# A change to a kernel

A Trainium2 kernel in raw Bass. Each change is traced through the code before it is run; then its result is given, and at the end why.

## The inputs

From the reference program:

~~~python
D_MODEL = 1024
BATCH = 1
SEQ = 256
DEPTH = 2
N_MIXERS = 2
N_ATTN_LAYERS = (DEPTH + 1) // 2
N_GDN_LAYERS = DEPTH // 2
D_FF = 2816
NORM_EPS = 1e-6
ATTN_Q_HEADS = 16
ATTN_KV_HEADS = 4
ATTN_HEAD_DIM = 64
ATTN_GROUP = ATTN_Q_HEADS // ATTN_KV_HEADS
WINDOW = 128
ATTN_BLOCK = 128
ROPE_DIM = ATTN_HEAD_DIM // 4
ROPE_THETA = 500000.0
ATTN_Q_W = ATTN_Q_HEADS * ATTN_HEAD_DIM
ATTN_KV_W = ATTN_KV_HEADS * ATTN_HEAD_DIM
ATTN_IN = ATTN_Q_W + 2 * ATTN_KV_W
GDN_HEADS = 8
GDN_DK = 128
GDN_DV = 128
GDN_CONV = 4
GDN_CHUNK = 64
GDN_QK_W = GDN_HEADS * GDN_DK
GDN_V_W = GDN_HEADS * GDN_DV
GDN_CONV_W = 2 * GDN_QK_W + GDN_V_W
GDN_IN = GDN_CONV_W + GDN_V_W + 2 * GDN_HEADS
kernel_name = "hybrid_swa_sink_gdn_macaron"
_drawn_inputs = setup_inputs
def setup_inputs(seed: int = 0) -> dict:
    key = jax.random.key(seed)
    ks = jax.random.split(key, 24)
    f32 = jnp.float32
    def nrm(k, shape, fan_in):
        return jax.random.normal(k, shape, f32) * (fan_in ** -0.5)
    def gain(k, shape):
        return 1.0 + 0.05 * jax.random.normal(k, shape, f32)
    x = jax.random.normal(ks[0], (BATCH, SEQ, D_MODEL), f32)
    positions = (jnp.arange(SEQ, dtype=jnp.int32)[None, :]
                 + jax.random.randint(ks[1], (BATCH, 1), 0, 4096, dtype=jnp.int32))
    dt = jnp.exp(jax.random.uniform(ks[17], (N_GDN_LAYERS, GDN_HEADS), f32, np.log(1e-3), np.log(1e-1)))
    return {
        "x": x,
        "positions": positions,
        "ffn1_norm": gain(ks[2], (DEPTH, D_MODEL)),
        "ffn1_w_gate_up": nrm(ks[3], (DEPTH, D_MODEL, 2 * D_FF), D_MODEL),
        "ffn1_w_down": nrm(ks[4], (DEPTH, D_FF, D_MODEL), D_FF),
        "mix_norm": gain(ks[5], (DEPTH, D_MODEL)),
        "ffn2_norm": gain(ks[6], (DEPTH, D_MODEL)),
        "ffn2_w_gate_up": nrm(ks[7], (DEPTH, D_MODEL, 2 * D_FF), D_MODEL),
        "ffn2_w_down": nrm(ks[8], (DEPTH, D_FF, D_MODEL), D_FF),
        "attn_w_in": nrm(ks[9], (N_ATTN_LAYERS, D_MODEL, ATTN_IN), D_MODEL),
        "attn_b_in": 0.02 * jax.random.normal(ks[10], (N_ATTN_LAYERS, ATTN_IN), f32),
        "attn_sinks": jax.random.normal(ks[11], (N_ATTN_LAYERS, ATTN_Q_HEADS), f32),
        "attn_w_out": nrm(ks[12], (N_ATTN_LAYERS, ATTN_Q_W, D_MODEL), ATTN_Q_W),
        "attn_b_out": 0.02 * jax.random.normal(ks[13], (N_ATTN_LAYERS, D_MODEL), f32),
        "gdn_w_in": nrm(ks[14], (N_GDN_LAYERS, D_MODEL, GDN_IN), D_MODEL),
        "gdn_conv_w": nrm(ks[15], (N_GDN_LAYERS, GDN_CONV, GDN_CONV_W), GDN_CONV),
        "gdn_A_log": jnp.log(jax.random.uniform(ks[16], (N_GDN_LAYERS, GDN_HEADS), f32, 1.0, 16.0)),
        "gdn_dt_bias": dt + jnp.log(-jnp.expm1(-dt)),
        "gdn_norm_w": gain(ks[18], (N_GDN_LAYERS, GDN_DV)),
        "gdn_w_out": nrm(ks[19], (N_GDN_LAYERS, GDN_V_W, D_MODEL), GDN_V_W),
        "final_norm": gain(ks[20], (D_MODEL,)),
    }
def setup_inputs(seed=0):
    import zlib
    import numpy as np
    out = dict(_drawn_inputs(seed))
    spreads = {}
    factors = {'gdn_norm_w': 2.681}
    for name, (base, spread) in spreads.items():
        noise = np.random.default_rng([zlib.crc32(name.encode()), seed]).standard_normal(out[name].shape)
        drawn = base * np.exp(spread * noise) if base else spread * noise
        out[name] = __import__('jax').numpy.asarray(drawn.astype(out[name].dtype))
    for name, factor in factors.items():
        out[name] = (out[name] * factor).astype(out[name].dtype)
    return out
~~~

## The kernel

This version passes the check below. Parts that the changes do not touch are left out, as marked.

~~~python
from contextlib import ExitStack
import numpy as np
import concourse.bass as bass
from concourse import mybir
ALU = mybir.AluOpType
ACT = mybir.ActivationFunctionType
F32 = mybir.dt.float32
F32R = mybir.dt.float32r
I32 = mybir.dt.int32
AX = mybir.AxisListType.X
P = 128
D = 1024
SEQ = 256
TT = SEQ // P
# ... lines 15 to 19 left out
BANK = 512
UNIT = 2048
RING = 4
HQ, HKV, DH = 16, 4, 64
PAIRS = HQ // 2
# ... lines 25 to 34 left out
FFN_UNITS = GU_UNITS + DOWN_UNITS
ATT_IN_UNITS, OUT_UNITS = 6, D // (2 * P)
GDN_IN_UNITS = 4 * NG * 2
U_FFN = [0] * 4
U_FFN[0] = 0
U_ATT = U_FFN[0] + FFN_UNITS
# ... lines 41 to 47 left out
E_FFN, E_ATT, E_GDN = [0, 2, 3, 5], 1, 4
GDN_COLS = [part * D + g * HG * DK for g in range(NG) for part in range(4)]
ATT_COLS = [D, 0, BANK]
A_LOADS = G_LOADS = 4
GATE_G = 7
NORM_ROWS, CONV_ROWS = 2 * 3 * KT, CONV * 3 * D // P
def norm_col(e, kt):
    return (e % 3) * 2 * KT + (e // 3) * KT + kt
def quarters(e):
    if e in (E_GDN, 6):
        return [(t, half) for t in range(TT) for half in range(2)]
    return [(t, half) for half in range(2) for t in range(TT)]
RSTD_FFN, RSTD_ATT, RSTD_GDN, RSTD_FINAL = [1, 3, 4, 7], 2, 4, 7
# ... lines 61 to 71 stand in the diff
U_BANK, O_BANK, W_BANK, S_BANK, QS_BANK = [2, 0], [7, 3], 3, 6, 1
RHO, RK = 12, 13
FILLS_G = 14
TWO_PI = 2 * np.pi
# ... lines 76 to 79 left out
def build(nc, x, positions, ffn1_norm, ffn1_w_gate_up, ffn1_w_down, mix_norm, ffn2_norm,
# ... lines 81 to 83 left out
    with ctx:
        def sb(name, shape, dt=F32, where=ctx):
            return where.enter_context(nc.sbuf_tensor(name, shape, dt))
        def sem(name):
            return ctx.enter_context(nc.semaphore(name))
        x_sb = sb("x_sb", [P, TT, D])
        xT_hi = sb("xT_hi", [P, KT, SEQ], F32R)
        xT_lo = sb("xT_lo", [P, KT, SEQ], F32R)
# ... lines 92 to 103 stand in the diff
        with ExitStack() as ffn_mem:
            hT_hi = sb("hT_hi", [P, DFF // P * SEQ], F32R, ffn_mem)
            hT_lo = sb("hT_lo", [P, DFF // P * SEQ], F32R, ffn_mem)
# ... lines 107 to 113 stand in the diff
            b_in = sb("b_in", [P, 3 * BANK], F32, att_mem)
            b_out = sb("b_out", [P, D], F32, att_mem)
            sink = sb("sink", [P, HQ], F32, att_mem)
            nsink = sb("nsink", [P, HQ], F32, att_mem)
# ... lines 118 to 127 stand in the diff
            sm_off = sb("sm_off", [P, TT * PAIRS, 2], F32, att_mem)
            sm_sink = sb("sm_sink", [P, TT * PAIRS, 2], F32, att_mem)
            sm_sum = sb("sm_sum", [P, TT * PAIRS, 2], F32, att_mem)
            sm_total = sb("sm_total", [P, TT * PAIRS, 2], F32, att_mem)
            sm_inv = sb("sm_inv", [P, TT * PAIRS, 2], F32, att_mem)
            pos_i = sb("pos_i", [P, TT], I32, att_mem)
            pos_f = sb("pos_f", [P, TT], F32, att_mem)
            invf = sb("invf", [P, 8, ROT], F32, att_mem)
            ang = sb("ang", [P, 2, TT, 8 * ROT], F32, att_mem)
            turns = sb("turns", [P, 2, TT, 8 * ROT], F32, att_mem)
            sincos = sb("sincos", [P, 2, TT, 8, ROT], F32, att_mem)
            rot = [sb(f"rot{i}", [P, 8, ROT], F32, att_mem) for i in range(4)]
        with ExitStack() as gdn_mem:
# ... lines 141 to 145 left out
            cT = [sb(f"{n}_T", [P, HG, SEQ], F32, gdn_mem) for n in "qkv"]
# ... lines 147 to 150 left out
            lower = sb("lower", [P, P], F32, gdn_mem)
            upper = sb("upper", [P, P], F32, gdn_mem)
            ones = sb("ones", [P, P], F32, gdn_mem)
            level = {b: sb(f"level{b}", [P, P], F32, gdn_mem) for b in [1] + LEVELS}
# ... lines 155 to 161 stand in the diff
                ba_T = sb("ba_T", [P, SEQ], F32, early)
            with ExitStack() as late:
                gU = sb("gU", [P, TT, HG, P], F32, late)
                Lm = [sb(f"Lm{t}", [P, HG, P], F32, late) for t in range(TT)]
# ... lines 166 to 169 left out
        bank = [ctx.enter_context(nc.psum_tensor(f"bank{i}", [P, BANK], F32)) for i in range(8)]
        ENTER_BANKS = [4, 2]
# ... lines 172 to 177 left out
        split_ready = sem("split_ready")
        unit_done = sem("unit_done")
        x_loaded = [sem(f"x_loaded{t}") for t in range(TT)]
        rows_loaded = sem("rows_loaded")
        conv_loaded = sem("conv_loaded")
        ident_ready = sem("ident_ready")
        cols_psum = sem("cols_psum")
# ... lines 185 to 191 stand in the diff
        ssq_ready = sem("ssq_ready")
        inv_ready = sem("inv_ready")
        rstd_ready = sem("rstd_ready")
        vec_step = sem("vec_step")
# ... lines 196 to 212 left out
        k_rot = sem("k_rot")
        v_both = sem("v_both")
        q_rot = sem("q_rot")
        a_fill = sem("a_fill")
        a_evac = sem("a_evac")
# ... lines 218 to 222 left out
        pv_done = sem("pv_done")
        o_hi_ready = sem("o_hi_ready")
        o_lo_ready = sem("o_lo_ready")
# ... lines 226 to 289 left out
        def _(sp):
            def load(u0, i, src):
                if u0 >= RING or looped(i):
                    sp.wait_ge(split_ready, u0 - RING + 1 + 4 * i)
                for half in range(2):
                    dst, s = src(half)
                    sp.dma_start(dst(w_raw[u0 % RING]), s).then_inc(raw_loaded[u0 % RING], 16)
# ... lines 297 to 336 left out
            for t in range(TT):
                sp.wait_ge(y_ready, t + 1)
                sp.dma_start(out[0, t * P:(t + 1) * P, :], y_sb[:, t, :]).then_inc(out_stored, 16)
            sp.wait_ge(out_stored, 16 * TT)
        @block.gpsimd
        def _(pool):
# ... lines 343 to 350 left out
            pool.wait_ge(unit_done, U_ATT)
# ... lines 352 to 361 left out
            def rotate(v, t, heads):
                r1, r2 = v[:, :, 0:ROT], v[:, :, ROT:2 * ROT]
                sin, cos = sincos[:, 0, t, 0:heads, :], sincos[:, 1, t, 0:heads, :]
                m = [r[:, 0:heads, :] for r in rot]
                pool.tensor_tensor(m[0], r1, cos, ALU.mult)
                pool.tensor_tensor(m[1], r2, sin, ALU.mult)
                pool.tensor_tensor(m[2], r2, cos, ALU.mult)
                after(pool.tensor_tensor(m[3], r1, sin, ALU.mult))
                pool.tensor_tensor(r1, m[0], m[1], ALU.subtract)
                return pool.tensor_tensor(r2, m[2], m[3], ALU.add)
            pool.wait_ge(rope_ready, 1)
            for t in range(TT):
                pool.wait_ge(k_row, t + 1)
                after(rotate(k_pad[t][:, :, 0, 0:DH], t, HKV))
                pool.tensor_copy(k_pad[t][:, :, 1, DH:P], k_pad[t][:, :, 0, 0:DH]).then_inc(k_rot, 1)
                pool.wait_ge(v_row, t + 1)
                pool.tensor_copy(v_pad[t][:, :, 1, DH:P], v_pad[t][:, :, 0, 0:DH]).then_inc(v_both, 1)
# ... lines 379 to 385 stand in the diff
            for t in range(TT):
                pool.wait_ge(xT_psum, 4 * E_ATT + 4)
                pool.wait_ge(ssq_ready, TT * (E_ATT + 1))
                pool.tensor_tensor(x_sb[:, t, :], x_sb[:, t, :], b_out[:], ALU.add).then_inc(bias_added, 1)
            pool.wait_ge(unit_done, U_GDN)
# ... lines 391 to 436 left out
        def _(act):
            steps = [0]
            def split_hi(u0, i=0):
                act.wait_ge(raw_loaded[u0 % RING], raw_wait(u0, i))
                if u0 >= RING:
                    act.wait_ge(unit_done, u0 - RING + 1 + 4 * i)
                act.activation(w_hi[u0 % RING][:], w_raw[u0 % RING][:], ACT.Copy).then_inc(hi_ready, 1)
            def square(e, t, src, junk):
                act.activation(junk, src, ACT.Square, accum_out=ssq[:, t:t + 1]).then_inc(ssq_ready, 1)
            def root(n, cols=slice(0, TT)):
                act.wait_ge(inv_ready, n)
                act.activation(rstd[:, cols], inv_ms[:, cols], ACT.Sqrt).then_inc(rstd_ready, 1)
            def enter_hi(e, ns=range(4)):
                for n in ns:
                    t, half = quarters(e)[n]
                    act.wait_ge(xT_psum, 4 * e + n + 1)
                    for j in range(4):
                        kt = 4 * half + j
                        z = act.activation(xT_hi[:, kt, t * P:(t + 1) * P],
                                           bank[ENTER_BANKS[t] + half][:, j * P:(j + 1) * P], ACT.Copy,
                                           scale=norm_cols[:, norm_col(e, kt):norm_col(e, kt) + 1])
                    z.then_inc(xT_hi_ready, 1)
            def hT_hi_part(f, j, i):
                act.wait_ge(hT_psum, NCH * f + j + 1 + 2 * i)
                act.activation(hT_hi[:, bass.ds((j + 2 * i) * BANK, BANK)], bank[4 + j % 2][:],
                               ACT.Copy).then_inc(hT_hi_ready, 1)
            def gate_chunk(f, j, i, before):
                u, c = U_FFN[f] + 2 * j, NCH * f + j
                act.wait_ge(unit_done, u + 2 + 4 * i)
                for t in range(TT):
                    if c >= 2 or looped(i):
                        act.wait_ge(h_ready, 2 * (c - 2) + t + 1 + 4 * i)
                    act.activation(silu_g[j % 2][:, t, :], bank[gu_banks(j)[t]][:, 0:FC], ACT.Silu,
                                   scale=rstd[:, t:t + 1]).then_inc(silu_ready, 1)
# ... lines 471 to 474 left out
            def ffn(f):
# ... lines 476 to 489 left out
                if f == 0:
                    act.wait_ge(cols_psum, 2)
                    act.activation(conv_cols[:], bank[5][:, 0:CONV_ROWS], ACT.Copy).then_inc(conv_cols_ready, 1)
# ... lines 493 to 496 left out
                for d in range(DOWN_UNITS - 1):
                    if u + GU_UNITS + d + RING < U_END:
                        split_hi(u + GU_UNITS + d + RING)
                    if d == 0:
                        hT_hi_part(f, NCH - 1, 0)
            for t in range(TT):
                act.dma_start(x_sb[:, t, :], x[0, t * P:(t + 1) * P, :]).then_inc(x_loaded[t], 16)
            act.dma_start(conv_rows[:],
                          gdn_conv_w[0].rearrange("j (t p) -> (j t) p", p=P)).then_inc(conv_loaded, 16)
            act.wait_ge(cols_psum, 1)
            act.activation(norm_cols[:], bank[0][:, 0:NORM_ROWS], ACT.Copy).then_inc(cols_ready, 1)
# ... lines 508 to 522 stand in the diff
            act.activation(sincos[:].rearrange("p s t h r -> p (s t h r)"),
                           ang[:].rearrange("p s t a -> p (s t a)"), ACT.Sin).then_inc(rope_ready, 1)
            def att_evac(f, dst, src):
                act.wait_ge(a_fill, f + 1)
                act.activation(dst, src, ACT.Copy).then_inc(a_evac, 1)
            split_hi(U_ATT + 4)
            split_hi(U_ATT + 5)
            for f in range(4):
                t, half = f // 2, f % 2
# ... lines 532 to 582 stand in the diff
            act.activation(wba_hi[:, :, 0:2 * GH], wba[:], ACT.Copy).then_inc(wba_hi_ready, 1)
            def conv(g, part):
                n = 4 * g + part
                act.wait_ge(unit_done, U_GDN + 2 * n + 2)
                for b in range(2):
                    for h in (2 * b, 2 * b + 1):
                        col = (CONV - 1) * 24 + part * 8 + HG * g + h
                        z = act.activation(cT[part][:, h, :], bank[CONV_BANKS[part][b]][:, (h % 2) * SEQ:(h % 2 + 1) * SEQ],
                                           ACT.Copy, scale=conv_cols[:, col:col + 1])
                    z.then_inc(conv_first, 1)
                split_hi(U_GDN + 2 * n + 4)
# ... lines 594 to 603 left out
            def g_copy(g, f, dst):
                act.wait_ge(g_fill, FILLS_G * g + f + 1)
                act.activation(dst, bank[4 + f % 2][:].rearrange("p (h n) -> p h n", h=HG),
                               ACT.Copy).then_inc(g_evac_act, 1)
            def copy(ready, value, dst, b, signal):
                act.wait_ge(ready, value)
                act.activation(dst, bank[b][:].rearrange("p (h n) -> p h n", h=HG), ACT.Copy).then_inc(signal, 1)
            for g in range(NG):
                conv(g, 0)
                if g == 0:
                    act.wait_ge(ba_psum, 1)
                    act.activation(ba_T[:], bank[6][:, 0:SEQ], ACT.Copy).then_inc(ba_ready, 1)
# ... lines 616 to 633 left out
                act.wait_ge(unit_done, U_GDN + 2 * n + 2)
# ... lines 635 to 661 left out
                for t in range(TT):
                    act.wait_ge(g_fill, FILLS_G * g + 12 + t + 1)
                    act.activation(g_oT_hi[:, HG * g:HG * (g + 1), t * P:(t + 1) * P],
                                   bank[4 + t][:].rearrange("p (h n) -> p h n", h=HG),
                                   ACT.Copy).then_inc(o_hi_ready, 1)
            for d in range(OUT_UNITS - 1):
                split_hi(U_GDN_OUT + d + RING)
            act.wait_ge(unit_done, U_FFN[3])
# ... lines 670 to 672 left out
            for t in range(TT):
                act.wait_ge(resid_ready, 4 * 5 + 2 * t + 2)
# ... lines 675 to 677 left out
        def _(dve):
# ... lines 679 to 683 left out
            def split_lo(u0, i=0):
                dve.wait_ge(hi_ready, u0 + 1 + 4 * i)
                dve.tensor_tensor(w_lo[u0 % RING][:], w_raw[u0 % RING][:], w_hi[u0 % RING][:].bitcast(F32),
                                  ALU.subtract).then_inc(split_ready, 1)
            def residual(e, n, factor):
                t, half = quarters(e)[n]
                if n < 3:
                    dve.wait_ge(acc_done, 3 * (e - 1) + n + 1)
                else:
                    dve.wait_ge(unit_done, RESIDUAL_UNIT[e - 1])
                dve.scalar_tensor_tensor(x_sb[:, t, half * BANK:(half + 1) * BANK], bank[ACC[t][half]][:],
                                         factor, x_sb[:, t, half * BANK:(half + 1) * BANK],
                                         ALU.mult, ALU.add).then_inc(resid_ready, 1)
            def enter_lo(e, n):
                t, half = quarters(e)[n]
                dve.wait_ge(xT_hi_ready, 4 * e + n + 1)
                for j in range(4):
                    kt = 4 * half + j
# ... lines 702 to 705 left out
                z.then_inc(xT_lo_ready, 1)
# ... lines 707 to 710 left out
            def hT_lo_part(f, j, i):
                dve.wait_ge(hT_hi_ready, NCH * f + j + 1 + 2 * i)
                at = bass.ds((j + 2 * i) * BANK, BANK)
                dve.tensor_tensor(hT_lo[:, at], bank[4 + j % 2][:], hT_hi[:, at].bitcast(F32),
                                  ALU.subtract).then_inc(hT_lo_ready, 1)
            def gate_chunk(f, j, i, before):
                u, c = U_FFN[f] + 2 * j, NCH * f + j
                for t in range(TT):
# ... lines 719 to 721 left out
                    dve.scalar_tensor_tensor(h_row[j % 2][:, t, :], bank[gu_banks(j)[t]][:, FC:2 * FC],
                                             rstd[:, t:t + 1], silu_g[j % 2][:, t, :],
                                             ALU.mult, ALU.mult).then_inc(h_ready, 1)
                split_lo(u + 4, i)
                if before:
                    hT_lo_part(f, j - 1, i)
                split_lo(u + 5, i)
            def enter(e, factor, scaled=False):
                if scaled:
                    for t in range(TT):
                        for half in range(2):
# ... lines 733 to 742 stand in the diff
                else:
                    if e:
                        for n in range(3):
# ... lines 746 to 748 left out
                    if e == 0:
                        split_lo(1)
# ... lines 751 to 794 left out
            dve.wait_ge(unit_done, U_ATT + 2)
            dve.wait_ge(a_zero, 1)
            dve.wait_ge(rstd_ready, RSTD_ATT)
            for t in range(TT):
                for dst, col, signal in ((k_pad, 0, k_row), (v_pad, HKV * DH, v_row)):
                    dve.scalar_tensor_tensor(
                        dst[t][:, :, 0, 0:DH], bank[ATT_BANKS[0][t]][:, col:col + HKV * DH].rearrange(
                            "p (h d) -> p h d", d=DH), rstd[:, t:t + 1],
                        b_in[:, D + col:D + col + HKV * DH].rearrange("p (h d) -> p h d", d=DH),
# ... lines 804 to 827 stand in the diff
                    dve.wait_ge(score_read, s + 1)
                    after(dve.tensor_reduce(sm_max[:, s, :], pr, AX, ALU.max))
                    after(dve.scalar_tensor_tensor(sm_nmax[:, s, :], sm_max[:, s, :], -1.0,
# ... lines 831 to 837 stand in the diff
                    dve.wait_ge(exp_done, i + 1)
# ... lines 839 to 855 stand in the diff
            ffn(1, 1.0)
            ffn(2, 0.5)
            dve.wait_ge(conv_cols_ready, 1)
            enter(E_GDN, 0.5, scaled=True)
            split_lo(U_GDN + RING - 1)
            dve.wait_ge(wba_hi_ready, 1)
            dve.tensor_tensor(wba_lo[:, :, 0:2 * GH], wba[:], wba_hi[:, :, 0:2 * GH].bitcast(F32),
                              ALU.subtract).then_inc(wba_ready, 1)
            def conv(g, part):
                n = 4 * g + part
                for shift in range(1, CONV):
                    for h in range(HG):
# ... lines 868 to 870 left out
                        src = bank[CONV_BANKS[part][h // 2]]
# ... lines 872 to 885 left out
            for g in range(NG):
# ... lines 887 to 962 left out
                for n, b in enumerate(LEVELS):
# ... lines 964 to 968 left out
                    for t in range(TT):
                        if n < nl - 1:
                            dve.wait_ge(Z_psum, TT * ((nl - 1) * g + n) + t + 1)
                            dve.tensor_tensor(X[t][:].rearrange("p h n -> p (h n)"),
                                              X[t][:].rearrange("p h n -> p (h n)"), bank[Z_BANK[t]][:],
                                              ALU.subtract).then_inc(X_ready, 1)
                        dve.wait_ge(ZT_psum, TT * (nl * g + n) + t + 1)
                        dve.tensor_tensor(XT[t][:].rearrange("p h n -> p (h n)"),
                                          XT[t][:].rearrange("p h n -> p (h n)"), bank[ZT_BANK[t]][:],
                                          ALU.subtract).then_inc(XT_ready, 1)
# ... lines 979 to 1003 left out
                for t in range(TT):
                    dve.wait_ge(o_hi_ready, 4 + TT * g + t + 1)
                    dst = slice(t * P, (t + 1) * P)
                    dve.tensor_tensor(g_oT_lo[:, HG * g:HG * (g + 1), dst],
                                      bank[4 + t][:].rearrange("p (h n) -> p h n", h=HG),
                                      g_oT_hi[:, HG * g:HG * (g + 1), dst].bitcast(F32),
                                      ALU.subtract).then_inc(o_lo_ready, 1)
# ... lines 1011 to 1022 left out
        def _(pe):
            def products(out_ap, a, b, start, stop, **kw):
                pe.matmul(out_ap, a[0], b[0], start=start, stop=False, **kw)
                pe.matmul(out_ap, a[0], b[1], start=False, stop=False, **kw)
                return pe.matmul(out_ap, a[1], b[0], start=False, stop=stop, **kw)
            def xT(kt, t):
                at = slice(t * P, (t + 1) * P)
                return xT_hi[:, kt, at], xT_lo[:, kt, at]
            def ring(u0, at):
# ... lines 1032 to 1048 stand in the diff
                for t in range(TT):
                    if e is not None:
                        pe.wait_ge(xT_lo_ready, 4 * e + quarters(e).index((t, kh)) + 1)
                    for j in range(4):
                        z = products(bank[banks[t]][:], xT(4 * kh + j, t), ring(u0, slice(j * BANK, (j + 1) * BANK)),
                                     start=(kh == 0 and j == 0), stop=(kh == 1 and j == 3))
                    if t == TT - 1:
                        z.then_inc(unit_done, 1)
                    if e is not None and kh == 0:
# ... lines 1058 to 1072 left out
            def out_unit(u0, d, n, operand, ready, e):
                pe.wait_ge(split_ready, u0 + d + 1)
                for m, (t, half) in enumerate(quarters(e)):
                    ready(2 * d, t)
                    for j in range(2):
                        kt = 2 * d + j
# ... lines 1079 to 1081 left out
                    if m == 3:
                        z.then_inc(unit_done, 1)
# ... lines 1084 to 1091 left out
            def hT(kt, t):
                at = slice(kt * SEQ + t * P, kt * SEQ + (t + 1) * P)
                return hT_hi[:, at], hT_lo[:, at]
            def ffn(f, e_next):
                gate_chunk(f, 0, 0)
                if f == 0:
                    pe.wait_ge(conv_loaded, 16)
                    pe.transpose(bank[5][:, 0:CONV_ROWS], conv_rows[:],
                                 ident[0:CONV_ROWS, 0:CONV_ROWS]).then_inc(cols_psum, 1)
# ... lines 1101 to 1106 left out
                for d in range(DOWN_UNITS):
                    out_unit(U_FFN[f] + GU_UNITS, d, DOWN_UNITS, hT,
                             lambda kt, t: pe.wait_ge(hT_lo_ready, NCH * f + kt // 2 + 1), e_next)
# ... lines 1110 to 1113 left out
            pe.transpose(bank[0][:, 0:NORM_ROWS], norm_rows[:], ident[0:NORM_ROWS, 0:NORM_ROWS]).then_inc(cols_psum, 1)
            for n in range(2):
                enter(0, n)
            ffn(0, E_ATT)
            def a_bank(f):
                if f >= 2:
                    pe.wait_ge(a_evac, f - 1)
                return bank[4 + f % 2]
            def a_fill4(f, sources):
                b = a_bank(f)
# ... lines 1124 to 1171 stand in the diff
                                              start=(m == 0), stop=(m == 3))
                        z.then_inc(pv_done, 1)
            def att_o(kt, t):
                at = slice(t * P, (t + 1) * P)
# ... lines 1176 to 1182 stand in the diff
                t = f % 2
                if f < 2:
                    if g:
                        pe.wait_ge(o_lo_ready, 4 + TT * (g - 1) + t + 1)
# ... lines 1187 to 1191 left out
                    pe.wait_ge(g_evac_act, 8 * g + 2 + (f - 8) + 1)
                for h in range(HG):
                    z = pe.transpose(bank[4 + t][:, h * P:(h + 1) * P], source(t, h), ident[:])
                z.then_inc(g_fill, 1)
# ... lines 1196 to 1202 stand in the diff
                        z = products(bank[banks[h // 2]][:, (h % 2) * SEQ:(h % 2 + 1) * SEQ],
                                     ring(u0, slice(j * BANK + h * P, j * BANK + (h + 1) * P)),
                                     (xT_hi[:, kt, :], xT_lo[:, kt, :]),
                                     start=(kt == 0 and h % 2 == 0), stop=(kt == KT - 1),
                                     skip_group_check=True)
                z.then_inc(unit_done, 1)
# ... lines 1209 to 1213 left out
            nl = len(LEVELS)
            for g in range(NG):
                u = U_GDN + 8 * g
                tile = [slice(t * P, (t + 1) * P) for t in range(TT)]
# ... lines 1218 to 1224 stand in the diff
                        z = products(bank[6][:, 0:SEQ], (wba_hi[:, kt, :], wba_lo[:, kt, :]),
                                     (xT_hi[:, kt, :], xT_lo[:, kt, :]), start=(kt == 0), stop=(kt == KT - 1))
                    z.then_inc(ba_psum, 1)
                channel_unit(u + 2, 0, CONV_BANKS[1])
                if g == 0:
                    pe.wait_ge(ba_ready, 1)
                    for t in range(TT):
                        z = pe.transpose(bank[7][:, tile[t]], ba_T[:, tile[t]], ident[:])
                    z.then_inc(dec_psum, 1)
                channel_unit(u + 3, 1, CONV_BANKS[1])
# ... lines 1235 to 1313 left out
            def gdn_o(kt, t):
                at = slice(t * P, (t + 1) * P)
                return g_oT_hi[:, kt, at], g_oT_lo[:, kt, at]
            for d in range(OUT_UNITS):
                out_unit(U_GDN_OUT, d, OUT_UNITS, gdn_o,
                         lambda kt, t: pe.wait_ge(o_lo_ready, 4 + TT * (kt // HG) + t + 1), E_FFN[3])
# ... lines 1320 to 1338 left out
~~~

## The check

Each version is built for the chip and then run in the instruction-level simulator with its race detector on. The run must end, and the outputs must be finite and agree with the reference within bounds. A version can fail by a data race, a semaphore race, a deadlock, NaN or inf, wrong values, a read of memory that it has not written, or a refusal by the build. The simulator fills memory that was never written with NaN and refuses most reads of bytes that still belong to an earlier tile.

## Change 1, to the kernel above

~~~diff
--- before.py
+++ after.py
@@ -61,11 +61,21 @@
 RESIDUAL_UNIT = [U_ATT, U_FFN[1], U_FFN[2], U_GDN, U_FFN[3], U_END]
 PHASE_UNIT = [U_FFN[0], U_ATT, U_FFN[1], U_FFN[2], U_GDN, U_FFN[3]]
 ATT_BANKS = [(6, 7), (0, 1), (2, 3)]
-ITEMS = [(t, p) for t in range(TT) for p in range(PAIRS)]
-FILLS = [(0, (2 * n, 2 * n + 1)) for n in range(HKV)] + [(1, (PAIRS + p,)) for p in range(PAIRS)]
-ITEM_FILL = [n for n, (_, items) in enumerate(FILLS) for _ in items]
-OT_STEP = [PAIRS + 3, 2 * PAIRS + 2]
-OT_PV = [(HKV // 2, HKV), (HKV + PAIRS // 2, HKV + PAIRS)]
+HALF_PAIRS = PAIRS // 2
+ITEMS = [(t, p) for c in range(2) for t in range(TT) for p in range(c * HALF_PAIRS, (c + 1) * HALF_PAIRS)]
+FILLS = [f for i in range(0, len(ITEMS), 2)
+         for f in ([(i, i + 1)] if ITEMS[i][0] == 0 else [(i,), (i + 1,)])]
+ITEM_FILL = [n for n, items in enumerate(FILLS) for _ in items]
+STEPS = len(ITEMS) + 3
+PROBS = 6
+Q_BIAS_STEP, Q_STEP = 4, 5
+FIRST_FILLS = 6
+Q_FILL = FIRST_FILLS + sum(items[-1] + 2 <= Q_STEP for items in FILLS)
+FILL_NO = [FIRST_FILLS + n + (2 if items[-1] + 2 > Q_STEP else 0) for n, items in enumerate(FILLS)]
+OUTS = [(c, t) for c in range(2) for t in range(TT)]
+OUT_LAST = [max(i for i, (t1, p) in enumerate(ITEMS) if t1 == t and p // HALF_PAIRS == c) for c, t in OUTS]
+OUT_PV = [ITEM_FILL[i] + 1 for i in OUT_LAST]
+OUT_STEP = [i + 4 for i in OUT_LAST]
 CONV_BANKS = [(0, 1), (2, 3), (6, 7)]
 R_BANK, KK_BANK, QK_BANK = [2, 3], [6, 0], [7, 1]
 Y_BANK, Z_BANK, ZT_BANK = [2, 3], [6, 0], [7, 1]
@@ -92,12 +102,14 @@
         w_raw = [sb(f"w_raw{i}", [P, UNIT]) for i in range(RING)]
         w_hi = [sb(f"w_hi{i}", [P, UNIT], F32R) for i in range(RING)]
         w_lo = [sb(f"w_lo{i}", [P, UNIT], F32R) for i in range(RING)]
+        y_sb = sb("y_sb", [P, TT, D])
         ident = sb("ident", [P, P])
         norm_rows = sb("norm_rows", [NORM_ROWS, P])
         norm_cols = sb("norm_cols", [P, NORM_ROWS])
         conv_rows = sb("conv_rows", [CONV_ROWS, P])
         conv_cols = sb("conv_cols", [P, CONV_ROWS])
         ssq = sb("ssq", [P, TT])
+        diag_rstd = sb("diag_rstd", [P, TT, P])
         mean_sq = sb("mean_sq", [P, TT])
         inv_ms = sb("inv_ms", [P, TT])
         rstd = sb("rstd", [P, TT])
@@ -107,7 +119,6 @@
             silu_g = [sb(f"silu_g{i}", [P, TT, FC], F32, ffn_mem) for i in range(2)]
             h_row = [sb(f"h_row{i}", [P, TT, FC], F32, ffn_mem) for i in range(2)]
             final_w = sb("final_w", [P, D], F32, ffn_mem)
-            y_sb = sb("y_sb", [P, TT, D], F32, ffn_mem)
         with ExitStack() as att_mem:
             a_oT_hi = sb("a_oT_hi", [P, KT, SEQ], F32R, att_mem)
             a_oT_lo = sb("a_oT_lo", [P, KT, SEQ], F32R, att_mem)
@@ -118,10 +129,9 @@
             k_pad = [sb(f"k_pad{t}", [P, HKV, 2, P], F32, att_mem) for t in range(TT)]
             v_pad = [sb(f"v_pad{t}", [P, HKV, 2, P], F32, att_mem) for t in range(TT)]
             kzT = sb("kzT", [P, HKV, 2, SEQ], F32, att_mem)
-            q_row = sb("q_row", [P, 2, TT, BANK], F32, att_mem)
             qT = sb("qT", [P, PAIRS, SEQ], F32, att_mem)
             score_mask = sb("score_mask", [P, 2, P], F32, att_mem)
-            prob = [sb(f"prob{i}", [P, 2, SEQ], F32, att_mem) for i in range(3)]
+            prob = [sb(f"prob{i}", [P, 2, SEQ], F32, att_mem) for i in range(PROBS)]
             probT = [sb(f"probT{i}", [P, BANK], F32, att_mem) for i in range(2)]
             sm_max = sb("sm_max", [P, TT * PAIRS, 2], F32, att_mem)
             sm_nmax = sb("sm_nmax", [P, TT * PAIRS, 2], F32, att_mem)
@@ -155,7 +165,6 @@
             AqkT = [sb(f"AqkT{t}", [P, HG, P], F32, gdn_mem) for t in range(TT)]
             sc = sb("sc", [P, 14, TT, HG], F32, gdn_mem)
             with ExitStack() as early:
-                xs = sb("xs", [P, TT, D], F32, early)
                 wba = sb("wba", [P, KT, 2 * GH], F32, early)
                 wba_hi = sb("wba_hi", [P, KT, P], F32R, early)
                 wba_lo = sb("wba_lo", [P, KT, P], F32R, early)
@@ -185,7 +194,7 @@
         cols_ready = sem("cols_ready")
         conv_cols_ready = sem("conv_cols_ready")
         resid_ready = sem("resid_ready")
-        xs_ready = sem("xs_ready")
+        diag_ready = sem("diag_ready")
         xT_psum = sem("xT_psum")
         xT_hi_ready = sem("xT_hi_ready")
         xT_lo_ready = sem("xT_lo_ready")
@@ -379,7 +388,7 @@
             for c in range(2):
                 for t in range(TT):
                     pool.wait_ge(q_biased, 2 * c + t + 1)
-                    rotate(q_row[:, c, t, :].rearrange("p (h d) -> p h d", d=DH), t,
+                    rotate(y_sb[:, t, c * BANK:(c + 1) * BANK].rearrange("p (h d) -> p h d", d=DH), t,
                            BANK // DH).then_inc(q_rot, 1)
                     pool.wait_ge(q_rot, 2 * c + t + 1)
             pool.wait_ge(a_loaded, 16 * A_LOADS)
@@ -508,15 +517,15 @@
             act.wait_ge(cols_ready, 1)
             split_hi(0)
             ffn(0)
+            enter_hi(E_ATT)
             act.wait_ge(unit_done, U_ATT)
             act.dma_start(b_in[:], attn_b_in[0:1, :].broadcast_to([P, 3 * BANK])).then_inc(a_loaded, 16)
             act.dma_start(b_out[:], attn_b_out[0:1, :].broadcast_to([P, D])).then_inc(a_loaded, 16)
             act.dma_start(sink[:], attn_sinks[0:1, :].broadcast_to([P, HQ])).then_inc(a_loaded, 16)
             act.dma_start(pos_i[:], positions.rearrange("o (t p) -> p (o t)", p=P),
                           allow_slow_non_contiguous=True).then_inc(a_loaded, 16)
-            enter_hi(E_ATT)
             for t in range(TT):
-                square(E_ATT, t, x_sb[:, t, :], q_row[:, t].rearrange("p t n -> p (t n)"))
+                square(E_ATT, t, x_sb[:, t, :], y_sb[:, t, :])
             split_hi(U_ATT + RING - 1)
             root(RSTD_ATT)
             act.wait_ge(angle_ready, 1)
@@ -532,51 +541,51 @@
                 att_evac(f, kzT[:, 2 * half:2 * half + 2, :, t * P:(t + 1) * P],
                          bank[4 + f % 2][:].rearrange("p (k e n) -> p k e n", k=2, e=2))
             split_hi(U_ATT + 6)
-            split_hi(U_ATT + 7)
-            for f in range(4, 8):
-                c, t = (f - 4) // 2, f % 2
-                att_evac(f, qT[:, 4 * c:4 * c + 4, t * P:(t + 1) * P],
-                         bank[4 + f % 2][:].rearrange("p (k n) -> p k n", k=4))
-                if f == 5:
-                    split_hi(U_ATT + 8)
-                    split_hi(U_ATT + 9)
-            for s in range(len(ITEMS) + 3):
+            def q_evac(c, f0):
+                for t in range(TT):
+                    att_evac(f0 + t, qT[:, 4 * c:4 * c + 4, t * P:(t + 1) * P],
+                             bank[4 + (f0 + t) % 2][:].rearrange("p (k n) -> p k n", k=4))
+            q_evac(0, 4)
+            for s in range(STEPS + 1):
                 if s < len(ITEMS):
                     t, p = ITEMS[s]
                     keys = (t + 1) * P
-                    pr = prob[s % 3]
+                    pr = prob[s % PROBS]
                     act.wait_ge(max_ready, s + 1)
                     for h in range(2):
                         act.activation(pr[:, h, 0:keys], pr[:, h, 0:keys], ACT.Exp,
                                        bias=sm_nmax[:, s, h:h + 1], accum_out=sm_sum[:, s, h:h + 1])
                     act.activation(sm_sink[:, s, :], sm_off[:, s, :], ACT.Exp).then_inc(exp_done, 1)
-                for n, (t, items) in enumerate(FILLS):
+                for n, items in enumerate(FILLS):
                     if items[-1] == s - 2:
                         if n >= 2:
                             act.wait_ge(pv_done, n - 1)
-                        att_evac(8 + n, probT[n % 2][:], bank[4 + n % 2][:])
-                for t in range(TT):
-                    if s == OT_STEP[t]:
-                        for half in range(2):
-                            act.wait_ge(pv_done, OT_PV[t][half])
-                            act.activation(a_oT_hi[:, 4 * half:4 * half + 4, t * P:(t + 1) * P],
-                                           bank[2 * t + half][:].rearrange("p (k n) -> p k n", k=4),
-                                           ACT.Copy).then_inc(o_hi_ready, 1)
+                        att_evac(FILL_NO[n], probT[n % 2][:], bank[4 + FILL_NO[n] % 2][:])
+                if s == Q_STEP:
+                    q_evac(1, Q_FILL)
+                for n, (c, t) in enumerate(OUTS):
+                    if s == OUT_STEP[n]:
+                        act.wait_ge(pv_done, OUT_PV[n])
+                        act.activation(a_oT_hi[:, 4 * c:4 * c + 4, t * P:(t + 1) * P],
+                                       bank[2 * c + t][:].rearrange("p (k n) -> p k n", k=4),
+                                       ACT.Copy).then_inc(o_hi_ready, 1)
+            for n in range(7, 10):
+                split_hi(U_ATT + n)
             for d in range(OUT_UNITS - 1):
                 split_hi(U_ATT_OUT + d + RING)
             ffn(1)
             ffn(2)
+            for t in range(TT):
+                act.wait_ge(resid_ready, 4 * (E_GDN - 1) + 2 * t + 2)
+                square(E_GDN, t, x_sb[:, t, :], y_sb[:, t, :])
+                root(RSTD_GDN + t + 1, slice(t, t + 1))
+            enter_hi(E_GDN)
             act.wait_ge(unit_done, U_GDN)
             act.dma_start(wba[:], gdn_w_in[0].rearrange("(t p) n -> p t n", p=P)[:, :, 4 * D:4 * D + 2 * GH]
                           ).then_inc(g_loaded, 16)
             act.dma_start(head_vec[:, 0, :], gdn_A_log[0:1, :].broadcast_to([P, GH])).then_inc(g_loaded, 16)
             act.dma_start(head_vec[:, 1, :], gdn_dt_bias[0:1, :].broadcast_to([P, GH])).then_inc(g_loaded, 16)
             act.dma_start(norm_w[:], gdn_norm_w[0:1, :].broadcast_to([P, DK])).then_inc(g_loaded, 16)
-            for t in range(TT):
-                act.wait_ge(resid_ready, 4 * (E_GDN - 1) + 2 * t + 2)
-                square(E_GDN, t, x_sb[:, t, :], xs[:, t, :])
-                root(RSTD_GDN + t + 1, slice(t, t + 1))
-            enter_hi(E_GDN)
             split_hi(U_GDN + RING - 1)
             act.wait_ge(wba_zero, 1)
             act.wait_ge(g_loaded, 16 * G_LOADS)
@@ -733,10 +742,8 @@
                             residual(e, 2 * t + half, factor)
                         inverse_rms(TT * e + t + 1, slice(t, t + 1))
                         dve.wait_ge(rstd_ready, RSTD_GDN + t + 1)
-                        for half in range(2):
-                            at = slice(half * BANK, (half + 1) * BANK)
-                            dve.tensor_scalar(xs[:, t, at], x_sb[:, t, at], rstd[:, t:t + 1], None,
-                                              ALU.mult).then_inc(xs_ready, 1)
+                        dve.tensor_scalar(diag_rstd[:, t, :], ident[:], rstd[:, t:t + 1], None,
+                                          ALU.mult).then_inc(diag_ready, 1)
                     for n in range(4):
                         enter_lo(e, n)
                     split_lo(PHASE_UNIT[e] + 2)
@@ -804,24 +811,24 @@
                         ALU.mult, ALU.add).then_inc(signal, 1)
             split_lo(U_ATT + 4)
             split_lo(U_ATT + 5)
-            for c in range(2):
+            def q_bias(c):
                 dve.wait_ge(unit_done, U_ATT + 4 + 2 * c)
                 for t in range(TT):
-                    dve.scalar_tensor_tensor(q_row[:, c, t, :], bank[ATT_BANKS[1 + c][t]][:], rstd[:, t:t + 1],
+                    dve.scalar_tensor_tensor(y_sb[:, t, c * BANK:(c + 1) * BANK], bank[ATT_BANKS[1 + c][t]][:], rstd[:, t:t + 1],
                                              b_in[:, c * BANK:(c + 1) * BANK], ALU.mult,
                                              ALU.add).then_inc(q_biased, 1)
-                split_lo(U_ATT + 6 + 2 * c)
-                split_lo(U_ATT + 7 + 2 * c)
+            q_bias(0)
+            split_lo(U_ATT + 6)
             dve.wait_ge(a_mask, 1)
-            for s in range(len(ITEMS) + 1):
+            for s in range(STEPS + 1):
                 if s < len(ITEMS):
                     t, p = ITEMS[s]
                     keys = (t + 1) * P
-                    pr = prob[s % 3][:, :, 0:keys]
+                    pr = prob[s % PROBS][:, :, 0:keys]
                     mask = score_mask[:, 1, :] if t == 0 else score_mask[:].rearrange("p b k -> p (b k)")
                     dve.wait_ge(score_done, s + 1)
-                    if s >= 3:
-                        dve.wait_ge(a_fill, 8 + ITEM_FILL[s - 3] + 1)
+                    if s >= PROBS:
+                        dve.wait_ge(a_fill, FILL_NO[ITEM_FILL[s - PROBS]] + 1)
                     dve.scalar_tensor_tensor(pr, bank[6 + s % 2][:, 0:2 * keys].rearrange("p (h k) -> p h k", h=2),
                                              DH ** -0.5, mask.unsqueeze(1).broadcast_to([P, 2, keys]),
                                              ALU.mult, ALU.add).then_inc(score_read, 1)
@@ -831,7 +838,7 @@
                                                    nsink[:, 2 * p:2 * p + 2], ALU.mult, ALU.min))
                     dve.tensor_tensor(sm_off[:, s, :], sink[:, 2 * p:2 * p + 2], sm_nmax[:, s, :],
                                       ALU.add).then_inc(max_ready, 1)
-                if s:
+                if 0 < s <= len(ITEMS):
                     i = s - 1
                     t, p = ITEMS[i]
                     keys = (t + 1) * P
@@ -839,17 +846,21 @@
                     after(dve.tensor_tensor(sm_total[:, i, :], sm_sum[:, i, :], sm_sink[:, i, :], ALU.add))
                     after(dve.reciprocal(sm_inv[:, i, :], sm_total[:, i, :]))
                     for h in range(2):
-                        z = dve.tensor_scalar(prob[i % 3][:, h, 0:keys], prob[i % 3][:, h, 0:keys],
+                        z = dve.tensor_scalar(prob[i % PROBS][:, h, 0:keys], prob[i % PROBS][:, h, 0:keys],
                                               sm_inv[:, i, h:h + 1], None, ALU.mult)
                     z.then_inc(prob_ready, 1)
-            for t in range(TT):
-                for half in range(2):
-                    dve.wait_ge(o_hi_ready, 2 * t + half + 1)
-                    dst = slice(t * P, (t + 1) * P)
-                    dve.tensor_tensor(a_oT_lo[:, 4 * half:4 * half + 4, dst],
-                                      bank[2 * t + half][:].rearrange("p (k n) -> p k n", k=4),
-                                      a_oT_hi[:, 4 * half:4 * half + 4, dst].bitcast(F32),
-                                      ALU.subtract).then_inc(o_lo_ready, 1)
+                if s == Q_BIAS_STEP:
+                    q_bias(1)
+                for n, (c, t) in enumerate(OUTS):
+                    if s == OUT_STEP[n]:
+                        dve.wait_ge(o_hi_ready, n + 1)
+                        dst = slice(t * P, (t + 1) * P)
+                        dve.tensor_tensor(a_oT_lo[:, 4 * c:4 * c + 4, dst],
+                                          bank[2 * c + t][:].rearrange("p (k n) -> p k n", k=4),
+                                          a_oT_hi[:, 4 * c:4 * c + 4, dst].bitcast(F32),
+                                          ALU.subtract).then_inc(o_lo_ready, 1)
+            for n in range(7, 10):
+                split_lo(U_ATT + n)
             for d in range(OUT_UNITS - 2):
                 split_lo(U_ATT_OUT + d + RING)
             dve.wait_ge(bias_added, TT)
@@ -1032,17 +1043,20 @@
                 return w_hi[u0 % RING][:, at], w_lo[u0 % RING][:, at]
             def enter(e, n):
                 t, half = quarters(e)[n]
-                src = xs if e == E_GDN else x_sb
                 if e == 0:
                     pe.wait_ge(x_loaded[t], 16)
                 elif e == E_GDN:
-                    pe.wait_ge(xs_ready, n + 1)
+                    pe.wait_ge(diag_ready, t + 1)
                 else:
                     pe.wait_ge(resid_ready, 4 * (e - 1) + n + 1)
                 for j in range(4):
                     kt = 4 * half + j
-                    z = pe.transpose(bank[ENTER_BANKS[t] + half][:, j * P:(j + 1) * P],
-                                     src[:, t, kt * P:(kt + 1) * P], ident[:])
+                    dst = bank[ENTER_BANKS[t] + half][:, j * P:(j + 1) * P]
+                    src = x_sb[:, t, kt * P:(kt + 1) * P]
+                    if e == E_GDN:
+                        z = pe.matmul(dst, src, diag_rstd[:, t, :], start=True, stop=True)
+                    else:
+                        z = pe.transpose(dst, src, ident[:])
                 z.then_inc(xT_psum, 1)
             def in_unit(u0, i, kh, banks, e=None):
                 pe.wait_ge(split_ready, u0 + 1 + 4 * i)
@@ -1124,48 +1138,67 @@
                 for n, s in enumerate(sources):
                     z = pe.transpose(b[:, n * P:(n + 1) * P], s, ident[:])
                 z.then_inc(a_fill, 1)
-            for n in range(3):
+            def q_part(ms):
+                for m in ms:
+                    kh, t, j = m // 8, m // 4 % 2, m % 4
+                    if m % 8 == 0:
+                        pe.wait_ge(split_ready, U_ATT + 4 + kh + 1)
+                    z = products(bank[ATT_BANKS[2][t]][:], xT(4 * kh + j, t),
+                                 ring(U_ATT + 4 + kh, slice(j * BANK, (j + 1) * BANK)),
+                                 start=(kh == 0 and j == 0), stop=(kh == 1 and j == 3))
+                    if m % 8 == 7:
+                        z.then_inc(unit_done, 1)
+            def q_fills(c, f):
+                for t in range(TT):
+                    pe.wait_ge(q_rot, 2 * c + t + 1)
+                    a_fill4(f + t, [y_sb[:, t, c * BANK + m * P:c * BANK + (m + 1) * P] for m in range(4)])
+            for n in range(2):
                 for kh in range(2):
                     in_unit(U_ATT + 2 * n + kh, 0, kh, ATT_BANKS[n], E_ATT if n == 0 else None)
-                if n == 1:
-                    for t in range(TT):
-                        pe.wait_ge(k_rot, t + 1)
-                        for half in range(2):
-                            a_fill4(2 * t + half, [k_pad[t][:, 2 * half + m // 2, m % 2, :] for m in range(4)])
-            for c in range(2):
-                for t in range(TT):
-                    pe.wait_ge(q_rot, 2 * c + t + 1)
-                    a_fill4(4 + 2 * c + t, [q_row[:, c, t, m * P:(m + 1) * P] for m in range(4)])
+            for t in range(TT):
+                pe.wait_ge(k_rot, t + 1)
+                for half in range(2):
+                    a_fill4(2 * t + half, [k_pad[t][:, 2 * half + m // 2, m % 2, :] for m in range(4)])
+                q_part(range(4 * t, 4 * t + 4))
+            q_fills(0, 4)
+            q_part(range(8, 10))
             pe.wait_ge(v_both, TT)
-            for s in range(len(ITEMS) + 3):
+            for s in range(STEPS):
                 if s < len(ITEMS):
                     t, p = ITEMS[s]
-                    pe.wait_ge(a_evac, 6 if p < 4 else 8)
+                    pe.wait_ge(a_evac, FIRST_FILLS if p < HALF_PAIRS else Q_FILL + 2)
                     if s >= 2:
                         pe.wait_ge(score_read, s - 1)
                     keys = (t + 1) * P
                     pe.matmul(bank[6 + s % 2][:, 0:2 * keys].rearrange("p (h k) -> p h k", h=2),
                               qT[:, p, t * P:(t + 1) * P], kzT[:, p // 2, :, 0:keys],
                               start=True, stop=True).then_inc(score_done, 1)
-                for n, (t, items) in enumerate(FILLS):
+                if s < 3:
+                    q_part(range(10 + 2 * s, 12 + 2 * s))
+                for n, items in enumerate(FILLS):
+                    t, p = ITEMS[items[0]]
                     if items[-1] == s - 2:
                         pe.wait_ge(prob_ready, items[-1] + 1)
                         if t == 0:
-                            a_fill4(8 + n, [prob[i % 3][:, h, 0:P] for h in range(2) for i in items])
+                            a_fill4(FILL_NO[n], [prob[i % PROBS][:, h, 0:P] for h in range(2) for i in items])
                         else:
-                            a_fill4(8 + n, [prob[items[0] % 3][:, h, b * P:(b + 1) * P]
+                            a_fill4(FILL_NO[n], [prob[items[0] % PROBS][:, h, b * P:(b + 1) * P]
                                             for h in range(2) for b in range(2)])
+                if s == Q_STEP:
+                    q_fills(1, Q_FILL)
+                for n, items in enumerate(FILLS):
+                    t, p = ITEMS[items[0]]
                     if items[-1] == s - 3:
-                        pe.wait_ge(a_evac, 8 + n + 1)
+                        pe.wait_ge(a_evac, FILL_NO[n] + 1)
                         pT = probT[n % 2]
+                        b_out_T = bank[2 * (p // HALF_PAIRS) + t]
                         if t == 0:
-                            kv, at = n, slice((n % 2) * 2 * P, (n % 2) * 2 * P + 2 * P)
-                            o = bank[n // 2][:, at]
+                            kv = p // 2
+                            o = b_out_T[:, (p % 4) * P:(p % 4 + 2) * P]
                             pe.matmul(o, v_pad[0][:, kv, 0, :], pT[:, 0:2 * P], start=True, stop=False)
                             z = pe.matmul(o, v_pad[0][:, kv, 1, :], pT[:, 2 * P:4 * P], start=False, stop=True)
                         else:
-                            p = n - HKV
-                            o = bank[2 + p // 4][:, (p % 4) * P:(p % 4 + 1) * P]
+                            o = b_out_T[:, (p % 4) * P:(p % 4 + 1) * P]
                             for m in range(4):
                                 h, b = m // 2, m % 2
                                 z = pe.matmul(o, v_pad[b][:, p // 2, h, :], pT[:, m * P:(m + 1) * P],
@@ -1176,7 +1209,7 @@
                 return a_oT_hi[:, kt, at], a_oT_lo[:, kt, at]
             for d in range(OUT_UNITS):
                 out_unit(U_ATT_OUT, d, OUT_UNITS, att_o,
-                         lambda kt, t: pe.wait_ge(o_lo_ready, 4), E_FFN[1])
+                         lambda kt, t: pe.wait_ge(o_lo_ready, 2 * (kt // HALF_PAIRS) + t + 1), E_FFN[1])
             ffn(1, E_FFN[2])
             ffn(2, E_GDN)
             def g_transposes(g, f, source):
@@ -1196,7 +1229,7 @@
             def channel_unit(u0, kh, banks, e=None):
                 pe.wait_ge(split_ready, u0 + 1)
                 if e is not None:
-                    pe.wait_ge(xT_lo_ready, 4 * e + 4)
+                    pe.wait_ge(xT_lo_ready, 4 * e + quarters(e).index((TT - 1, kh)) + 1)
                 for h in range(HG):
                     for j in range(4):
                         kt = 4 * kh + j
@@ -1218,7 +1251,7 @@
                 if g:
                     pe.wait_ge(O_ready, TT * g)
                 for kh in range(2):
-                    channel_unit(u + kh, kh, CONV_BANKS[0], E_GDN if g == 0 and kh == 0 else None)
+                    channel_unit(u + kh, kh, CONV_BANKS[0], E_GDN if g == 0 else None)
                 if g == 0:
                     pe.wait_ge(wba_ready, 1)
                     for kt in range(KT):
~~~

### Trace

1. Hunks in order.
   - Constants: ITEMS reordered, FILLS flattened, PROBS=6, Q_STEP, FILL_NO, OUTS tables.
   - `y_sb` becomes permanent, `diag_rstd` is new, `q_row` and `xs` go, and `prob` has six slots.
   - `xs_ready` becomes `diag_ready`.
   - Pool rotates q inside `y_sb`.
   - ACT: `enter_hi(E_ATT)` is earlier, squares junk into `y_sb`, q evacuation is split, outputs are evacuated by OUTS, weight splits 7..9 come after the loop, and the GDN norm precedes its DMAs.
   - DVE: diagonal in place of `xs`, `q_bias`, and a 20-step loop.
   - PE: diagonal matmul, `q_part`, `q_fills`, output banks `2*c+t`, a finer `att_o` wait, and a finer `channel_unit` wait.

2. Tables by hand. ITEMS 0-3 are t0 p0-3, 4-7 are t1 p0-3, 8-11 are t0 p4-7, 12-15 are t1 p4-7. FILLS are (0,1),(2,3),4,5,6,7,(8,9),(10,11),12,13,14,15, so twelve. STEPS=19. Only the first two fills satisfy `items[-1] + 2 <= 5`, so Q_FILL=8 and FILL_NO is 6,7,10,11,...,19. The numbers 8 and 9 are left for q. OUT_LAST is 3,7,11,15, OUT_PV is 2,6,8,12, and OUT_STEP is 7,11,15,19. ACT and DVE loops run s=0..19, so the last output is covered.

3. Do PE and ACT agree on fill order? PE issues 0-3, 4, 5, then 6 at s=3, 7 at s=5, then 8 and 9 by `q_fills(1, Q_FILL)`, then 10 at s=6. ACT evacuates 6 at s=3, 7 at s=5, then `q_evac(1, Q_FILL)`, then 10 at s=6. Same sequence and same bank parity. `pe.wait_ge(a_evac, f - 1)` protects each bank reuse; for f=10 it asks 9, which the q evacuation of 8 supplies.

4. `q_part`: m=0-3 is kh0 t0, 4-7 kh0 t1, 8-11 kh1 t0, 12-15 kh1 t1. The ranges 0-3, 4-7, 8-9, then 10-11, 12-13, 14-15 at s=0,1,2 cover each once. Starts are at m=0 (bank 2) and m=4 (bank 3). Intervening fills use 4/5 and scores 6/7, so no other start clears these groups. `unit_done` rises at m=7 and m=15 to U_ATT+5 and U_ATT+6; `q_bias(1)` waits for U_ATT+6. Banks 2/3 were enter banks for t=1, and PE already waited for `xT_lo_ready` there.

5. Can the split chain lock? ACT does splits 4 and 5 before K evacuation, 6 after it. DVE does 4 and 5, `q_bias(0)`, then 6. PE needs split 4 inside the K fills and split 5 for m=8, both already available without q. Split 6 needs `unit_done` U_ATT+3 and frees on units that precede K. Splits 7, 8, 9 wait for units U_ATT+4, +5, +6, all reached by PE s=2, and only later output units need them. Sequence 4..9 then 10.. is unbroken on both engines.

6. First trips of softmax. PE s=0 waits `a_evac` 6, so K and q half 0 are in place; v_both and k_rot order it behind the DVE reads of banks 6/7. DVE s=0 posts max_ready 1, ACT posts exp_done 1, DVE s=1 posts prob_ready 1. DVE s=4 first needs exp_done 4, then runs `q_bias(1)`; Pool rotates; PE s=5 fills; ACT s=5 evacuates. These await DVE s=5 only for `max_ready` 6, and for that DVE s=5 needs only the score, which PE posted before `q_fills`. PE s=8 waits `a_evac` 10 before reading p4.

7. Slot reuse of `prob`: s=6 reuses slot 0 and waits a_fill 7 (fill 6, both items 0 and 1); s=8 waits 8; s=10 waits 11; s=15 reuses item 9 and waits `FILL_NO[6]+1`=15. Each fill is issued by PE at or before step s-1, so no lock. `probT` reuse waits `pv_done` n-1, which is PV of n-2.

8. PV addresses: items (2,3) give p=2, kv=1, bank 0 columns 256:512. Item 8 gives p=4, kv=2, bank 2 column 0. Item 15 gives p=7, bank 3 columns 384:512. ACT then reads `bank[2 * c + t]` into kt 4c..4c+3, matching. Banks 0/1 were read by q_bias(0), which precedes q_rot and hence the q fills; banks 2/3 by q_bias(1), before s=5, while their PV begins at s=12. Groups in one bank run one after another, so the bank-wide clearing that the Trainium skill's PSUM page describes does no harm.

9. Output steps. At s=7 ACT needs pv_done 2, given by PE s=6; that needs prob_ready 5 and a_evac 9, both earlier. DVE s=7 has already posted max_ready 8 before waiting o_hi_ready 1. At s=19 ACT needs pv_done 12, from PE s=18. No cycle.

10. `att_o` now waits `2 * (kt // HALF_PAIRS) + t + 1`: 1,2 for kt 0-3 and 3,4 above, matching OUTS order and the a_oT halves. Could an accumulator bank still be under read? PE has passed prob_ready 16, which DVE posts at s=16 after the outputs of s=7, 11 and 15. Only bank 3 can remain busy. The table ACC is left out, so membership of bank 3 is not shown. That residual risk stays open; enter transposes use 2-5 beside the residual reads, which suggests ACC elsewhere.

11. `y_sb` as q storage: ACT squares write it first; DVE's `rstd_ready` wait comes after them. PE reads only after q_rot, covering DVE and Pool writes. The GDN square writes it long after PE's reads. `enter_hi(E_ATT)` moved up needs only xT_psum, which follows every older PE read of xT; it still precedes the square and so orders it after the residuals.

12. Diagonal: `pe.matmul(dst, src, diag_rstd[:, t, :]...)` gives x transposed times diag, so column token is scaled by its rstd: the value `xs` gave. Both operands are fp32 SBUF, 128 columns into one bank. `ident` reaches DVE ordered through the earlier PE transposes and ACT copies. diag_ready t+1 follows both residual halves, via ssq and rstd. It increments once per t, as waited. Single-shot groups do not accumulate.

13. `channel_unit` kh=0 waits 4e+3: quarters 0 and 2 are kt 0-3 of both tiles; kh=1 waits 4e+4. It writes banks 0/1 while enter_lo may read bank 3, disjoint. The GDN square and enter precede `wait_ge(unit_done, U_GDN)` but touch only permanent buffers, and the DMAs into aliased memory still follow that wait.

14. Space: the permanent part gains 9 KiB; FFN gains 1 KiB net. Attention sheds `q_row` (8 KiB) and adds 6 KiB of `prob`. GDN's late part loses nothing and its total is partly left out; the listed buffers are far from filling it.

15. Weighing: counts, fill numbers and waits agree at first, middle and last trips. The riskiest new access is PE's output accumulation starting under the shorter `att_o` wait; prob_ready 16 closes banks 0-2, and bank 3 rests on unseen ACC. The forecast is a pass.

Verdict before the run: it passes the check (chance of passing: 84 in 100).

### Result

The version was refused by the build.

~~~text
AssertionError: ran out of SBUF while allocating tensor ang (dt.float32[128, 2, 2, 64]); need 1024B, have 352B (base=228992, top=229344)
  line 1369, in kernel: build(nc, *args)
  line 146, in build: ang = sb("ang", [P, 2, TT, 8 * ROT], F32, att_mem)
  line 96, in sb: return where.enter_context(nc.sbuf_tensor(name, shape, dt))
~~~

## Trying a fix

The build stops at `ang`: it needs 1024 B per partition where 352 B remain between base 228992 and top 229344. Behind it `turns`, `sincos` and the four `rot` tiles need 1024 B each in total, so the attention arena is 4096 - 352 = 3744 B short. Trace step 14 never summed it. Moving `y_sb` into permanent memory adds 8192 B under every arena and `diag_rstd` adds 1024 B; dropping `q_row` returns 8192 B, but `PROBS = 6` adds three 2048 B slots. The net rise is 7168 B, against 3424 B spare before. A repair must free 3744 B. `y_sb` and `diag_rstd` carry the change's early norm and diagonal product, so the slot count is the place: four slots free 4096 B, and every reuse reads `PROBS`.

~~~diff
--- before.py
+++ after.py
@@ -68,5 +68,5 @@
 ITEM_FILL = [n for n, items in enumerate(FILLS) for _ in items]
 STEPS = len(ITEMS) + 3
-PROBS = 6
+PROBS = 4
 Q_BIAS_STEP, Q_STEP = 4, 5
 FIRST_FILLS = 6
~~~

Attention should fit with 352 B over. With four slots, DVE step s waits for the fill of item s-4; PE issues that by step s-1, before the score DVE also awaits, so no cycle appears: step 6 awaits fill 7 from PE step 5. The main risk is the GDN late arena, which keeps the 9216 B permanent rise and is partly left out; a hidden race is a smaller one. Chance of passing: 66 in 100.

The patched version passed the check.

The run confirms that the attention buffers now fit and that the GDN arena, left open in the forecast, fits too; four slots pass the race, deadlock and value checks, though the patched version was not run on a chip. The patch cures the fault. It gives up two of the six `prob` slots, so a slot is reused four items later, still one more than before the change. The permanent `y_sb` and the diagonal product stay.

## Why change 1 failed

The rule is capacity: permanent buffers lie beneath each scope, so their sum and the buffers of the scopes open at one time must fit together in the usable part of a partition, which the Trainium skill's SBUF page puts at about 208 KiB. Before the change `y_sb` belonged to the FFN scope, whose memory attention uses again, and three `prob` slots left attention enough room.

On a chip. The build refuses this version, so no program exists and nothing reaches a chip.

The trace in hindsight. Step 14 went wrong. Its deltas for FFN and attention are right, but "Attention sheds `q_row` (8 KiB) and adds 6 KiB of `prob`" was never added to the 9 KiB of permanent growth, which lies under the attention scope too. It then turned to GDN, calling its listed buffers "far from filling it" without a sum. Step 15 left space out of its weighing, and its forecast of a pass was wrong.

The attention total could be formed. The printed permanent buffers come to 134240 B and the attention buffers through `invf` to 78096 B, together 212336 B before any padding. Of the usable part, about 212,800 B, that leaves about 500 B for four groups of 1024 B still to be allocated.

Step 10 left bank 3 open because ACC is not printed. The patched version keeps those lines and passed, so it was not a fault this check reports. The fill numbers and waits in steps 2 to 9 recount correctly for six slots.

To carry over. When a change adds a buffer, moves one to permanent memory or raises a slot count, add the permanent growth to each scope's own change, and sum in bytes the permanent buffers and the fullest set of scopes open together, through the last allocation.
